# A change to a kernel

A Trainium2 kernel in Tile for eight cores. Each change is traced through the code before it is run; then its result is given, and at the end why.

## The inputs

From the reference program:

~~~python
D_MODEL = 1024
BATCH = 1
SEQ = 2048
DEPTH = 1
CHUNK = 64
Q_BLOCK = 128
EPS = 1e-6
SB_HEADS = 8
SB_HEAD_DIM = 64
SB_WIDTH = SB_HEADS * SB_HEAD_DIM
MLA_HEADS = 8
MLA_NOPE_DIM = 64
MLA_ROPE_DIM = 32
MLA_V_DIM = 64
MLA_Q_LORA = 384
MLA_KV_LORA = 256
MLA_QK_DIM = MLA_NOPE_DIM + MLA_ROPE_DIM
MLA_WIDTH = MLA_HEADS * MLA_V_DIM
ROPE_THETA = 10000.0
N_BRANCH = 2
IN_SPLIT_SIZES = (SB_WIDTH, SB_WIDTH, SB_WIDTH, SB_WIDTH,
                  MLA_Q_LORA, MLA_KV_LORA, MLA_ROPE_DIM, MLA_WIDTH,
                  N_BRANCH * D_MODEL)
IN_COLS = sum(IN_SPLIT_SIZES)
kernel_name = "hybrid_stickbreaking_mla_gated_block"
_drawn_inputs = setup_float32
def setup_float32(seed: int = 0) -> dict:
    key = jax.random.key(0)
    ks = jax.random.split(key, 16)
    f32 = jnp.float32
    def nrm(k, shape, fan_in):
        return jax.random.normal(k, shape, f32) * (fan_in ** -0.5)
    def gain(k, n):
        return 1.0 + 0.01 * jax.random.normal(k, (DEPTH, n), f32)
    return {
        "x": jax.random.normal(ks[0], (BATCH, SEQ, D_MODEL), f32),
        "norm_in_g": gain(ks[1], D_MODEL),
        "w_in": nrm(ks[2], (DEPTH, D_MODEL, IN_COLS), D_MODEL),
        "b_gate": 0.1 * jax.random.normal(ks[3], (DEPTH, N_BRANCH * D_MODEL), f32),
        "q_norm_g": gain(ks[4], MLA_Q_LORA),
        "w_q_up": nrm(ks[5], (DEPTH, MLA_Q_LORA, MLA_HEADS * MLA_QK_DIM), MLA_Q_LORA),
        "kv_norm_g": gain(ks[6], MLA_KV_LORA),
        "w_kv_up": nrm(ks[7], (DEPTH, MLA_KV_LORA, MLA_HEADS * (MLA_NOPE_DIM + MLA_V_DIM)), MLA_KV_LORA),
        "w_o_sb": nrm(ks[8], (DEPTH, SB_WIDTH, D_MODEL), SB_WIDTH),
        "w_o_mla": nrm(ks[9], (DEPTH, MLA_WIDTH, D_MODEL), MLA_WIDTH),
        "w_out": nrm(ks[10], (DEPTH, D_MODEL, D_MODEL), D_MODEL),
        "norm_f_g": 1.0 + 0.01 * jax.random.normal(ks[11], (D_MODEL,), f32),
    }
def setup_float32(seed=0):
    import zlib
    import numpy as np
    out = dict(_drawn_inputs(seed))
    spreads = {}
    factors = {'norm_in_g': 8.0, 'b_gate': 7.292, 'q_norm_g': 8.0, 'kv_norm_g': 8.0, 'norm_f_g': 5.653}
    for name, (base, spread) in spreads.items():
        noise = np.random.default_rng([zlib.crc32(name.encode()), seed]).standard_normal(out[name].shape)
        drawn = base * np.exp(spread * noise) if base else spread * noise
        out[name] = __import__('jax').numpy.asarray(drawn.astype(out[name].dtype))
    for name, factor in factors.items():
        out[name] = (out[name] * factor).astype(out[name].dtype)
    return out
def setup_inputs():
    return {k: jnp.asarray(v).astype(jnp.bfloat16) for k, v in setup_float32(0).items()}
~~~

## The kernel

This version passes the check below.

~~~python
import numpy as np
import ml_dtypes
import concourse.bass as bass
from concourse import mybir
F32 = mybir.dt.float32
BF = mybir.dt.bfloat16
HF = mybir.dt.float16
ALU = mybir.AluOpType
AF = mybir.ActivationFunctionType
AX = mybir.AxisListType
GROUPS = [list(range(8))]
EPS = 1e-6
NEG = -1.0e30
def input_shard_spec():
    return {}
def _rope_table():
    half = 16
    inv = (10000.0 ** (-np.arange(half, dtype=np.float32) / half)).astype(np.float32)
    out = np.zeros((8, 128, 2, 256), np.float32)
    for r in range(8):
        pos = np.concatenate([Q * 512 + r * 64 + np.arange(64) for Q in range(4)]).astype(np.float32)
        ang = inv[:, None] * pos[None, :]
        c, s = np.cos(ang), np.sin(ang)
        for hh in range(4):
            b = hh * 32
            out[r, b:b + 16, 0] = c
            out[r, b + 16:b + 32, 0] = c
            out[r, b:b + 16, 1] = -s
            out[r, b + 16:b + 32, 1] = s
    return out
def _consts():
    c = np.zeros((128, 1344), np.float32)
    c[:, 0:128] = np.eye(128)
    a = np.arange(128)[:, None]
    b = np.arange(128)[None, :]
    c[:, 128:256] = NEG
    key = a // 64 * 64 + (a - 1) % 64
    c[:, 256:384] = np.where(key < b, 0.0, NEG)
    c[0:64, 384:448] = NEG
    c[64:128, 448:512] = NEG
    c[:, 512:640] = np.where(key >= b, 1.0, 0.0)
    c[:, 640:768] = 1.0
    c[:, 960:1088] = np.eye(128, k=1) - np.eye(128)
    c[127, 1088] = 1.0
    c[127, 1216:1344] = 1.0
    c[:, 768:896] = NEG
    c[64:128, 896:960] = NEG
    return c.astype(ml_dtypes.bfloat16)
def kernel(tc, ins, outs):
    nc = tc.nc
    out = outs[0]
    x = ins["x"]
    w_in = ins["w_in"]
    pid = nc.sync.partition_id()
    ET = mybir.EngineType
    class Door:
        def __init__(self, outs_, sems, stream=None):
            self.outs, self.n, self.stream, self.cc = outs_, sems, stream, None
        def send(self, o, i, gather=False):
            if self.cc is None:
                with tc.collective(replica_groups=GROUPS, shared_outs=self.outs, sems=self.n, stream=self.stream) as self.cc:
                    self.sems = list(self.cc.sems)
                    self.go(o, i, gather)
            else:
                self.go(o, i, gather)
        def go(self, o, i, gather):
            s = self.sems.pop(0)
            if gather:
                n = self.cc.remote_dma_broadcast_einops(o, i, remote_sem=s, repeat="R p f -> S p R f")
            else:
                n = self.cc.remote_dma_broadcast_einops(o, i, remote_sem=s, rearrange="R p S f -> S p R f")
            self.cc.wait_inc(s, n, acquire=[o])
    def a2a(*pairs):
        door = Door([o for o, _ in pairs], len(pairs))
        for o, i in pairs:
            door.send(o, i)
    def after(ins_, dep):
        tc.add_manual_dep(ins_.ins, dep.ins.name, mybir.DependencyInfo(mybir.DependencyClass.Sync, mybir.DependencyReason.DATA), reason="queue order of the loads")
    P = tc.sbuf_pool(name="pers", bufs=1)
    man = tc.manual_schedule(engines={ET.PE, ET.Activation, ET.DVE, ET.SP, ET.Pool})
    with P as P, man:
        guard = [tc.psum_pool(name="ps", bufs=1)]
        ps = guard[0].__enter__()
        bank = [ps]
        def zt(name="z", dtype=F32):
            k = len(bank)
            return bank[-1].tile([128, (1024, 512, 512)[k - 1] * (4 // mybir.dt.size(dtype))], dtype, name=name, tag="zkb"[k - 1], bufs=(3, 8, 6)[k - 1])
        def banks(name):
            guard.pop().__exit__(None, None, None)
            guard.append(tc.psum_pool(name=name, bufs=1, reuse_waits="tile"))
            bank.append(guard[0].__enter__())
        def split(z, a):
            return z[:].rearrange("p (a b) -> p a b", a=a)
        cst = P.tile([128, 1344], BF, name="cst")
        ident = cst[:, 0:128]
        tri1 = cst[:, 256:384]
        tri2 = cst[:, 128:384]
        mask_m1 = cst[:, 384:448]
        mask_m2 = cst[:, 448:512]
        upto = cst[:, 512:640]
        allk = cst[:, 640:768]
        shd = cst[:, 960:1088]
        sh0 = cst[:, 1088:1216]
        last = cst[:, 1216:1344]
        identh = P.tile([128, 128], HF, name="identh")
        nhalf = P.tile([128, 1], F32, name="nhalf")
        x_sb = P.tile([128, 2, 1024], BF, name="x_sb")
        xT = P.tile([128, 8, 256], HF, name="xT")
        vecT = P.tile([128, 32], F32, name="vecT")
        nQK = P.tile([128, 2048], HF, name="nQK")
        nKQ = P.tile([128, 2048], HF, name="nKQ")
        vN = P.tile([128, 16, 64], HF, name="vN")
        dV = P.tile([128, 16, 64], HF, name="dV")
        nM = P.tile([97, 2, 2048], HF, name="nM")
        vaug = P.tile([128, 16, 65], HF, name="vaug")
        gsig = P.tile([128, 16, 256], HF, name="gsig")
        silug = P.tile([128, 8, 256], HF, name="silug")
        wgr = P.tile([128, 8, 8, 2, 64], BF, name="wgr", tag="wgr", bufs=1)
        wgl = [P.tile([128, 8, 1024], BF, name="wgl0", tag="wgl0", bufs=1)]
        cd = nc.inline_tensor(_consts(), name="cst_tab")
        rd = nc.inline_tensor(_rope_table(), name="rope_tab")
        win_v = w_in[0].rearrange("(k p) c -> p k c", p=128)
        nc.vector.memset(nhalf[:], -0.5)
        nc.gpsimd.memset(nM[96:97, 1, :], 1.0)
        nc.gpsimd.memset(vaug[:, :, 64:65], 2.0)
        L = {3: P.tile([128, 16, 512], HF, name="L3", tag="L3", bufs=1)}
        def qcols(tile, lo, hi, Q, c0):
            return tile[lo:hi, Q * 512 + c0:(Q + 1) * 512]
        soft_list = [(Q, pr) for Q in (3, 2, 1, 0) for pr in range(2 * Q + 1, -1, -1)]
        def softs(n):
            tiles = []
            for Q, pr in soft_list[:n]:
                z2 = zt("zs") if len(bank) == 1 else None
                for i, (kk, qq, lo) in enumerate(((nKQ, nQK, 0), (nQK, nKQ, 64))):
                    kt = 2 * pr + i
                    c0 = max(0, kt - 4 * Q) * 128
                    z = z2[:, i * 512:(i + 1) * 512] if z2 is not None else zt("zs")[:]
                    nc.tensor.matmul(z[:, c0:512], kk[lo:lo + 64, kt * 128:(kt + 1) * 128], qcols(qq, lo, lo + 64, Q, c0), start=True, stop=kt < 4 * Q)
                    tiles.append((Q, kt, c0, z))
            for Q, kt, c0, z in tiles:
                if kt >= 4 * Q:
                    nc.tensor.matmul(z[:, c0:c0 + 128], ident, tri1, start=False, stop=True)
            for Q, kt, c0, z in tiles:
                nc.scalar.activation(L[Q][:, kt, c0:512], z[:, c0:512], AF.Softplus)
            del soft_list[:n]
        carry = {}
        def gate(i):
            def unit(e):
                z = zt("zg")
                fused = len(bank) == 3
                b = 8 + (0, 2, 1, 3, 0, 0)[i] * 4 + e
                bias = vecT[:, b:b + 1]
                for k in range(8):
                    lw = wgr[:, k, (i - 4) * 4 + e, :, :] if i >= 4 else wgl[i // 2][:, k, ((i % 2) * 4 + e) * 128:((i % 2) * 4 + e + 1) * 128]
                    nc.tensor.matmul(z[:, 0:256], lw, xT[:, k, :], start=(k == 0), stop=(k == 7))
                if i >= 4:
                    nc.vector.tensor_copy(silug[:, (i - 4) * 4 + e, :], z[:, 0:256])
                elif fused:
                    nc.scalar.activation(gsig[:, i * 4 + e, :], z[:, 0:256], AF.Tanh, bias=bias, scale=0.5)
                else:
                    nc.vector.tensor_scalar(gsig[:, i * 4 + e, :], z[:, 0:256], 0.5, bias, ALU.mult, ALU.add)
            return [lambda e=e: unit(e) for e in range(4)]
        def sums(Q, kt):
            Lq, nk = L[Q], 4 * Q + 4
            if kt == nk - 1:
                carry[Q, kt] = None
            elif kt == nk - 2:
                carry[Q, kt] = (Lq[:, nk - 1, 256:512], 256)
            else:
                s = P.tile([128, 512], HF, name="s", tag="s", bufs=14)
                eng = nc.gpsimd if len(bank) == 3 and Q == 2 else nc.vector
                if kt == nk - 3:
                    eng.memset(s[:, 0:256], 0.0)
                    eng.tensor_tensor(s[:, 256:512], Lq[:, nk - 1, 256:512], Lq[:, nk - 2, 256:512], ALU.add)
                else:
                    eng.tensor_tensor(s[:], carry[Q, kt + 1][0], Lq[:, kt + 1, :], ALU.add)
                carry[Q, kt] = (s[:], 0)
        order = [(Q, kt) for Q in (2, 0, 1) for kt in range(4 * Q + 3, -1, -1)]
        done = [0]
        def soft_ready(Q, kt):
            return all((Q, pr) not in soft_list for pr in range((kt + 1) // 2, 2 * Q + 2))
        def more(n, lim):
            for _ in range(n):
                if done[0] < min(lim, len(order)) and soft_ready(*order[done[0]]):
                    sums(*order[done[0]])
                    done[0] += 1
        def mix(u, v):
            keyed = [((i + 0.5) / len(l), j, f) for j, l in enumerate((u, v)) for i, f in enumerate(l)]
            return [f for _, _, f in sorted(keyed, key=lambda t: t[:2])]
        def pace(units, slots):
            for _ in range(-(-len(units) // slots)):
                if units:
                    units.pop(0)()
        with tc.sbuf_pool(name="ph1", bufs=1) as S:
            wqk = S.tile([128, 8, 1024], BF, name="wqk", tag="wqk", bufs=1)
            wv = S.tile([128, 8, 512], BF, name="wv", tag="wv", bufs=1)
            wc = S.tile([128, 8, 672], BF, name="wc", tag="wc", bufs=1)
            wqu = S.tile([128, 3, 768], BF, name="wqu")
            wkvu = S.tile([128, 2, 1024], BF, name="wkvu")
            rope = S.tile([128, 2, 256], F32, name="rope")
            vec = S.tile([8, 128], BF, name="vec")
            vec2 = S.tile([32, 128], BF, name="vec2")
            st = S.tile([128, 8], F32, name="st")
            wz = S.tile([128, 512], BF, name="wz")
            nc.vector.memset(wz[:], 0.0)
            zw = zt("zw")
            for i in range(13):
                nc.tensor.matmul(zw[:, 0:512], wz[:, 0:128], wz[:], start=True, stop=True)
            xv = x[0].rearrange("(t h s) d -> h s t d", t=2, h=2)
            for h in range(2):
                nc.sync.dma_start(out=x_sb[h * 64:h * 64 + 64], in_=xv[h, bass.ds(pid * 64, 64)])
            nc.scalar.dma_start(out=cst[:], in_=cd[:, :])
            nc.scalar.dma_start(out=vec[0:8, :], in_=ins["norm_in_g"][0].rearrange("(a b) -> a b", b=128))
            nc.scalar.activation(st[:, 7:8], nhalf[:], AF.Abs_reciprocal_sqrt)
            nc.scalar.dma_start(out=vec2[0:16, :], in_=ins["b_gate"][0].rearrange("(a b) -> a b", b=128))
            nc.scalar.dma_start(out=vec2[16:19, :], in_=ins["q_norm_g"][0].rearrange("(a b) -> a b", b=128))
            nc.scalar.dma_start(out=vec2[19:21, :], in_=ins["kv_norm_g"][0].rearrange("(a b) -> a b", b=128))
            for i in range(2):
                nc.sync.dma_start(out=wqk[:, :, i * 512:(i + 1) * 512], in_=win_v[:, :, i * 512:(i + 1) * 512])
            nc.sync.dma_start(out=wc[:], in_=win_v[:, :, 2048:2720])
            nc.sync.dma_start(out=wqu[:], in_=ins["w_q_up"][0].rearrange("(k p) c -> p k c", p=128))
            nc.sync.dma_start(out=wkvu[:], in_=ins["w_kv_up"][0].rearrange("(k p) c -> p k c", p=128))
            nc.sync.dma_start(out=wv[:], in_=win_v[:, :, 1024:1536])
            nc.sync.dma_start(out=rope[:], in_=rd[bass.ds(pid, 1), :, :, :].rearrange("o p a b -> (o p) a b"))
            sqj = S.tile([128, 2, 1024], BF, name="sqj", tag="sM", bufs=1)
            nc.vector.tensor_copy(identh[:], ident)
            for t in range(2):
                nc.scalar.activation(sqj[:, t, 0:512], x_sb[:, t, 0:512], AF.Square, accum_out=st[:, t:t + 1])
                nc.vector.scalar_tensor_tensor(sqj[:, t, 512:1024], x_sb[:, t, 512:1024], 1.0, x_sb[:, t, 512:1024], ALU.mult, ALU.mult, accum_out=st[:, 2 + t:3 + t])
            vp = ps.tile([128, 2048], BF, name="vp", tag="z", bufs=3)
            nc.tensor.transpose(vp[:, 0:8], vec[0:8, :], cst[0:8, 0:8])
            dg = S.tile([128, 2, 128], HF, name="dg")
            hps = []
            for t in range(2):
                nc.vector.tensor_scalar(st[:, 2 + t:3 + t], st[:, 2 + t:3 + t], 1.0 / 1024, EPS, ALU.mult, ALU.add)
                nc.scalar.activation(st[:, 4 + t:5 + t], st[:, t:t + 1], AF.Abs_reciprocal_sqrt, scale=1.0 / 1024, bias=st[:, 2 + t:3 + t])
                nc.vector.tensor_scalar(dg[:, t, :], identh[:], st[:, 4 + t:5 + t], None, ALU.mult)
                if t == 0:
                    nc.vector.tensor_copy(vecT[:, 0:8], vp[:, 0:8])
                hp = zt("hp")
                hps.append(hp)
                for k in range(8):
                    nc.tensor.matmul(hp[:, k * 128:(k + 1) * 128], x_sb[:, t, k * 128:(k + 1) * 128], dg[:, t, :], start=True, stop=True)
            for t in range(2):
                ts_ = slice(t * 128, (t + 1) * 128)
                nc.vector.tensor_tensor(xT[:, 0:4, ts_], split(hps[t], 8)[:, 0:4], vecT[:, 0:4].unsqueeze(2).to_broadcast([128, 4, 128]), ALU.mult)
                for k in range(4, 8):
                    nc.scalar.activation(xT[:, k, ts_], hps[t][:, k * 128:(k + 1) * 128], AF.Copy, scale=vecT[:, k:k + 1])
            def heads(z, dst, cols, scale=1.0, act=2):
                zz = split(z, 4)
                dv = dst[:, :, cols].rearrange("p (a e) f -> p a e f", e=2)
                for i in range(4):
                    a, e = i // 2 * 2, i % 2
                    o, v = dv[:, a:a + 2, e, :], zz[e * 64:e * 64 + 64, a:a + 2]
                    got = nc.scalar.mul(o, v, scale) if i < act else nc.vector.tensor_scalar_mul(o, v, scale)
                return got
            sQK = S.tile([128, 8, 256], HF, name="sQK")
            for i in range(2):
                z = zt()
                for e in range(4):
                    c0 = (i * 4 + e) * 128
                    for k in range(8):
                        nc.tensor.matmul(z[:, e * 256:(e + 1) * 256], wqk[:, k, c0:c0 + 128], xT[:, k, :], start=(k == 0), stop=(k == 7))
                qk_done = heads(z, sQK[i * 64:(i + 1) * 64], slice(0, 256), 0.125 if i == 0 else 1.0)
            rQK = S.tile([128, 8, 256], HF, name="rQK")
            rKQ = S.tile([128, 8, 256], HF, name="rKQ")
            a2a((rQK[:], sQK[:]), (rKQ[0:64], sQK[64:128]), (rKQ[64:128], sQK[0:64]))
            wg = S.tile([128, 8, 1024], BF, name="wg", tag="wqk", bufs=1)
            for i in range(2):
                d = nc.sync.dma_start(out=wg[:, :, i * 512:(i + 1) * 512], in_=win_v[:, :, (1536, 2720)[i]:(2048, 3232)[i]])
                after(d, qk_done)
            for i in range(2):
                d = nc.sync.dma_start(out=wgl[0][:, :, i * 512:(i + 1) * 512], in_=win_v[:, :, 3232 + i * 1024:3744 + i * 1024])
                after(d, qk_done)
            vp = ps.tile([128, 2048], BF, name="vp2", tag="z", bufs=3)
            nc.tensor.transpose(vp[:, 0:21], vec2[0:21, :], cst[0:21, 0:21])
            nc.vector.tensor_copy(vecT[:, 8:29], vp[:, 0:21])
            nc.vector.tensor_scalar_mul(vecT[:, 8:24], vecT[:, 8:24], 0.5)
            gsc = S.tile([128, 5], F32, name="gsc")
            nc.vector.tensor_scalar_mul(gsc[:, 0:3], vecT[:, 24:27], float(np.sqrt(384.0 / 96.0)))
            nc.vector.tensor_scalar_mul(gsc[:, 3:5], vecT[:, 27:29], 16.0)
            ones = S.tile([128, 128], BF, name="ones")
            nc.vector.memset(ones[:], 1.0)
            wkr = S.tile([128, 8, 64], BF, name="wkr")
            nc.vector.tensor_copy(wkr[:, :, 0:32], wc[:, :, 640:672])
            nc.vector.tensor_copy(wkr[:, :, 32:48], wc[:, :, 656:672])
            nc.vector.tensor_copy(wkr[:, :, 48:64], wc[:, :, 640:656])
            wqr = S.tile([128, 3, 2, 8, 32], BF, name="wqr")
            wqu_v = wqu[:].rearrange("p k (h e) -> p k h e", e=96)
            wqn = S.tile([128, 3, 8, 64], BF, name="wqn")
            wkn = S.tile([128, 2, 8, 64], BF, name="wkn")
            wkv_v = wkvu[:].rearrange("p k (h e) -> p k h e", e=128)
            for j in range(3):
                nc.vector.tensor_copy(wqn[:, j], wqu_v[:, j, :, 0:64])
            for j in range(2):
                nc.vector.tensor_copy(wkn[:, j], wkv_v[:, j, :, 0:64])
            for j in range(3):
                nc.vector.tensor_copy(wqr[:, j, 0, :, :], wqu_v[:, j, :, 64:96])
                nc.vector.tensor_copy(wqr[:, j, 1, :, 0:16], wqu_v[:, j, :, 80:96])
                nc.vector.tensor_copy(wqr[:, j, 1, :, 16:32], wqu_v[:, j, :, 64:80])
            latA, latB = zt("latA"), zt("latB")
            dsts = [latA[:, 0:256], latA[:, 256:512], latA[:, 512:768], latB[:, 0:256], latB[:, 256:512], latA[0:64, 768:1024]]
            sq = S.tile([128, 5, 256], BF, name="sq")
            for j in (0, 1, 2, 5, 3, 4):
                for k in range(8):
                    lw = wkr[:, k, :] if j == 5 else wc[:, k, j * 128:(j + 1) * 128]
                    nc.tensor.matmul(dsts[j], lw, xT[:, k, :], start=(k == 0), stop=(k == 7))
                if j == 2:
                    nc.scalar.activation(sq[:, 0:3, :], latA[:, 0:768].rearrange("p (a b) -> p a b", a=3), AF.Square)
            nc.scalar.activation(sq[:, 3:5, :], latB[:, 0:512].rearrange("p (a b) -> p a b", a=2), AF.Square)
            sM = S.tile([96, 8, 512], HF, name="sM", tag="sM", bufs=1)
            kt1 = S.tile([32, 256], F32, name="kt1")
            kt2 = S.tile([32, 256], F32, name="kt2")
            nc.vector.tensor_tensor(kt1[:], latA[0:32, 768:1024], rope[0:32, 0, :], ALU.mult)
            nc.vector.tensor_tensor(kt2[:], latA[32:64, 768:1024], rope[32:64, 1, :], ALU.mult)
            nc.vector.tensor_tensor(kt1[:], kt1[:], kt2[:], ALU.add)
            for eng, o, i, hi in ((nc.gpsimd, nKQ, rKQ, 0), (nc.vector, nQK, rQK, 0), (nc.gpsimd, nQK, rQK, 1), (nc.vector, nKQ, rKQ, 1)):
                ov = o[hi * 64:hi * 64 + 64].rearrange("p (q r f) -> p q r f", q=4, r=8)
                iv = i[hi * 64:hi * 64 + 64].rearrange("p r (q f) -> p q r f", q=4)
                if eng is nc.vector:
                    eng.tensor_copy(ov, iv)
                else:
                    eng.tensor_copy(ov[:, :, :, 1:64], iv[:, :, :, 0:63])
                    eng.tensor_copy(ov[:, :, :, 0:1], iv[:, :, :, 63:64])
            sV = [S.tile([128, 8, 2, 2, 64], HF, name=f"sV{b}") for b in range(2)]
            def vrows(z, b, t):
                nc.scalar.copy(sV[b][:, :, t, 0, :], z.rearrange("p (a b) -> p a b", a=8))
            def vdup(b):
                nc.gpsimd.tensor_copy(sV[b][0:64, :, :, 1, :], sV[b][64:128, :, :, 0, :])
                nc.gpsimd.tensor_copy(sV[b][64:128, :, :, 1, :], sV[b][0:64, :, :, 0, :])
            def values(b):
                return rVV[:, b], sV[b][:].rearrange("p s t v f -> p s (t v f)")
            zv = [ps.tile([128, 512], F32, name=f"zv{t}", tag=("pvs", "pvm")[t], bufs=1) for t in range(2)]
            for t in range(2):
                for k in range(8):
                    nc.tensor.matmul(zv[t][:], xT[:, k, t * 128:(t + 1) * 128], wv[:, k, :], start=(k == 0), stop=(k == 7))
                if t == 0:
                    for b, js in ((0, (0, 1, 2)), (1, (3, 4))):
                        for i, j in enumerate(js):
                            nc.tensor.matmul(latB[:, 512 + b * 256:768 + b * 256], ones[:], sq[:, j, :], start=(i == 0), stop=(i == len(js) - 1))
            cn = S.tile([128, 5, 256], HF, name="cn")
            inv = S.tile([128, 2, 256], F32, name="inv")
            nc.vector.tensor_scalar(inv[:, 0, :], latB[:, 512:768], 384.0 * EPS, None, ALU.add)
            nc.vector.tensor_scalar(inv[:, 1, :], latB[:, 768:1024], 256.0 * EPS, None, ALU.add)
            nc.scalar.activation(inv[:], inv[:], AF.Abs_reciprocal_sqrt)
            for j in (3, 4, 0, 1, 2):
                nc.vector.scalar_tensor_tensor(cn[:, j, :], dsts[j], gsc[:, j:j + 1], inv[:, 0 if j < 3 else 1, :], ALU.mult, ALU.mult)
            for t in range(2):
                vrows(zv[t][:], 0, t)
            nc.gpsimd.tensor_copy(sM[64:96, :, 256:512], kt1[:].unsqueeze(1).to_broadcast([32, 8, 256]))
            vdup(0)
            z = zt()
            for t in range(2):
                for j in range(2):
                    nc.tensor.matmul(z[:, t * 512:(t + 1) * 512], cn[:, 3 + j, t * 128:(t + 1) * 128], wkv_v[:, j, :, 64:128], start=(j == 0), stop=(j == 1))
            for t in range(2):
                vrows(z[:, t * 512:(t + 1) * 512], 1, t)
            vdup(1)
            z = zt()
            for e in range(4):
                for j in range(2):
                    nc.tensor.matmul(z[:, e * 256:(e + 1) * 256], wkn[:, j, e * 2:e * 2 + 2, :], cn[:, 3 + j, :], start=(j == 0), stop=(j == 1))
            heads(z, sM[0:64], slice(256, 512))
            softs(1)
            z = zt()
            for v in range(2):
                for q4 in range(2):
                    for j in range(3):
                        o = (v * 2 + q4) * 256
                        nc.tensor.matmul(z[:, o:o + 256], wqr[:, j, v, q4 * 4:q4 * 4 + 4, :], cn[:, j, :], start=(j == 0), stop=(j == 2))
            r1 = S.tile([128, 2, 256], HF, name="r1")
            r2 = S.tile([128, 2, 256], HF, name="r2")
            zz = split(z, 4)
            nc.vector.tensor_tensor(r1[:], zz[:, 0:2], rope[:, 0, :].unsqueeze(1).to_broadcast([128, 2, 256]), ALU.mult)
            nc.vector.tensor_tensor(r2[:], zz[:, 2:4], rope[:, 1, :].unsqueeze(1).to_broadcast([128, 2, 256]), ALU.mult)
            for i in range(4):
                nc.vector.tensor_tensor(sM[64:96, :, 0:256].rearrange("p (q i) f -> p i q f", i=4)[:, i], r1[i * 32:(i + 1) * 32], r2[i * 32:(i + 1) * 32], ALU.add)
            z = zt()
            for e in range(4):
                for j in range(3):
                    nc.tensor.matmul(z[:, e * 256:(e + 1) * 256], wqn[:, j, e * 2:e * 2 + 2, :], cn[:, j, :], start=(j == 0), stop=(j == 2))
            heads(z, sM[0:64], slice(0, 256), act=3)
            rM = S.tile([96, 8, 512], HF, name="rM", tag="wc", bufs=1)
            rVV = S.tile([128, 2, 8, 256], HF, name="rVV", tag="wv", bufs=1)
            a2a(values(0), values(1), (rM[:], sM[:]))
            for k in range(8):
                nc.gpsimd.tensor_copy(wgr[:, k].rearrange("p h b d -> p b h d"), wg[:, k, :].rearrange("p (b h d) -> p b h d", b=2, h=8))
            def assemble_qk():
                for i in range(2):
                    got = nc.vector.tensor_copy(nM[0:96, i, :].rearrange("p (q r f) -> p q r f", q=4, r=8), rM[:, :, i * 256:(i + 1) * 256].rearrange("p r (q f) -> p q r f", q=4))
                return got
            def assemble_v():
                for b in range(2):
                    rv = rVV[:, b].rearrange("p r (t v f) -> p t v r f", t=2, v=2)
                    for hi in range(2):
                        for par in range(2):
                            o = (vaug[:, :, 0:64] if b else vN[:]).rearrange("p (t q j) f -> p t q j f", t=2, q=2)
                            for t in range(2):
                                nc.gpsimd.tensor_copy(o[hi * 64:hi * 64 + 64, t, par], rv[hi * 64:hi * 64 + 64, t, par ^ hi, hi::2, :])
            units = gate(0) + gate(1)
            banks("ps2")
            got = None
            while len(soft_list) > 12:
                softs(min(2, len(soft_list) - 12))
                pace(units, (len(soft_list) - 11) // 2 + 1)
                if got is None and len(soft_list) <= 15:
                    got = assemble_qk()
            assemble_v()
        with tc.sbuf_pool(name="ph2", bufs=1, reuse_waits="tile") as S:
            wgl.append(S.tile([128, 8, 1024], BF, name="wgl1", tag="wgl1", bufs=1))
            for Q in (1, 2, 0):
                L[Q] = S.tile([128, 4 * Q + 4, 512], HF, name=f"L{Q}", tag=f"L{Q}", bufs=1)
            for Q in (2, 1, 0):
                for i in (1, 3):
                    nc.gpsimd.memset(L[Q][:, 4 * Q + i, (i - 1) * 128:i * 128], 0.0)
            wo = S.tile([128, 2, 4, 1024], BF, name="wo")
            gfb = S.tile([128, 512], BF, name="gfb")
            x4 = S.tile([128, 4, 512], BF, name="x4")
            pvs, pvm = {}, {}
            osend = [S.tile([128, 8, 64], BF, name=f"os{t}") for t in range(4)]
            orecv = [S.tile([128, 8, 64], BF, name=f"or{t}") for t in range(4)]
            def tanhs(Q):
                cols = slice(Q * 64, Q * 64 + 64)
                th = S.tile([128, 8, 64], HF, name="th", tag="th", bufs=2)
                def silu():
                    nc.scalar.activation(th[:], silug[:, :, cols], AF.Tanh, scale=0.5)
                def sig():
                    nc.scalar.activation(gsig[:, 0:8, cols], gsig[:, 0:8, cols], AF.Tanh)
                    nc.vector.scalar_tensor_tensor(silug[:, :, cols], th[:], 1.0, silug[:, :, cols], ALU.add, ALU.mult)
                return [silu, sig]
            def diffv():
                for t in range(2):
                    zz = zt("zd")[:]
                    nc.tensor.matmul(zz, shd, vN[:, t * 8:(t + 1) * 8, :], start=True, stop=False)
                    if t == 0:
                        nc.tensor.matmul(zz[:, 64:512], sh0, vN[:, 0:7, :], start=False, stop=True)
                    else:
                        nc.tensor.matmul(zz, sh0, vN[:, 7:15, :], start=False, stop=True)
                    nc.vector.tensor_copy(dV[:, t * 8:(t + 1) * 8], zz.rearrange("p (a b) -> p a b", a=8))
            def sb_tile(Q, pr, i, w):
                kt = 2 * pr + i
                c0 = max(0, kt - 4 * Q) * 128
                z = zt("zb")
                ca = None if Q == 3 else carry[Q, kt]
                nc.tensor.matmul(z[:, c0:512], upto, L[Q][:, kt, c0:512], start=True, stop=ca is None)
                if ca is not None:
                    c1 = max(c0, ca[1])
                    nc.tensor.matmul(z[:, c1:512], allk, ca[0][:, c1 - ca[1]:], start=False, stop=True)
                if Q == 3 and kt > 0:
                    row = L[Q][64:65, kt - 1, c0:512]
                    nc.vector.scalar_tensor_tensor(row, z[0:1, c0:512], 30000.0, row, ALU.min, ALU.add)
                nc.scalar.activation(w[:, i, c0:512], z[:, c0:512], AF.Exp, scale=-1.0)
            def sb_pv(Q, pr, w):
                if Q not in pvs:
                    pvs[Q] = bank[2].tile([128, 512], F32, name="pvs", tag="pvs", bufs=1)[:, 0:256].rearrange("p (a b) -> p a b", a=4)
                for i in (1, 0):
                    kt = 2 * pr + i
                    for j in range(max(0, kt - 4 * Q), 4):
                        nc.tensor.matmul(pvs[Q][:, j, :], w[:, i, j * 128:(j + 1) * 128], dV[:, kt, :], start=(kt == 4 * Q + 3 and j == 3), stop=False)
                        if kt == 0:
                            jt = 4 * Q + j
                            nc.tensor.matmul(pvs[Q][:, j, :], last, vN[:, jt, :], start=False, stop=(j == 3))
            def mla_z(Q, pr):
                diag = pr >= 2 * Q
                p = S.tile([128, 2, 512], BF, name="p", tag="p", bufs=3)
                for i in range(2):
                    kt = 2 * pr + i
                    c0 = max(0, kt - 4 * Q) * 128
                    z = zt("zm")
                    nc.tensor.matmul(z[:, c0:512], nM[:, 1, kt * 128:(kt + 1) * 128], nM[:, 0, Q * 512 + c0:(Q + 1) * 512], start=True, stop=not diag)
                    if diag:
                        nc.tensor.matmul(z[:, c0:c0 + 64], ident, mask_m2, start=False, stop=True)
                    nc.scalar.activation(p[:, i, c0:512], z[:, c0:512], AF.Exp)
                return p
            def mla_pv(Q, pr, p):
                if Q not in pvm:
                    pvm[Q] = bank[2].tile([128, 512], F32, name="pvm", tag="pvm", bufs=1)[:, 0:260].rearrange("p (a b) -> p a b", a=4)
                for i in range(2):
                    kt = 2 * pr + i
                    for j in range(max(0, kt - 4 * Q), 4):
                        nc.tensor.matmul(pvm[Q][:, j, :], p[:, i, j * 128:(j + 1) * 128], vaug[:, kt, :], start=(kt == 0 and j == 0), stop=(kt == 4 * Q + 3))
            def mla_max(Q):
                mc = S.tile([128, 4, 4], F32, name="mc", tag="mc", bufs=2)
                mb = S.tile([128, 4], HF, name="mb", tag="mb", bufs=2)
                wide = 4
                nch = (4 * Q + 4) // wide
                def unit(j, c):
                    n = min(wide, 4 * Q + j + 1 - c * wide)
                    z = zt("zx")
                    for h in range(0, n, 4):
                        m = min(4, n - h)
                        fin = c == nch - 1 and h + 4 >= n
                        nc.tensor.matmul(z[:, h * 128:(h + m) * 128], nM[0:96, 0, (4 * Q + j) * 128:(4 * Q + j + 1) * 128], nM[0:96, 1, (c * wide + h) * 128:(c * wide + h + m) * 128], start=True, stop=not fin)
                        if fin:
                            nc.tensor.matmul(z[:, n * 128 - 64:n * 128], ident, mask_m1, start=False, stop=True)
                    nc.vector.tensor_reduce(mc[:, j, c:c + 1], z[:, 0:n * 128], AX.X, ALU.max)
                def most():
                    nc.vector.tensor_reduce(mb[:], mc[:, :, 0:nch], AX.X, ALU.max)
                def turn():
                    mt = zt("mt")
                    for j in range(4):
                        nc.tensor.matmul(mt[0:1, j * 128:(j + 1) * 128], mb[:, j:j + 1], ident, start=True, stop=True)
                    nc.vector.tensor_scalar_mul(nM[96:97, 0, Q * 512:(Q + 1) * 512], mt[0:1, 0:512], -1.0)
                parts = [(j, c) for j in range(4) for c in range(nch)]
                if Q < 2:
                    return [lambda a=a, b=b: (unit(*a), unit(*b)) for a, b in zip(parts[::2], parts[1::2])] + [most, turn]
                return [lambda a=a: unit(*a) for a in parts] + [most, turn]
            def finish_quad(Q):
                ob = S.tile([128, 4, 128], BF, name="ob", tag="ob", bufs=2)
                rec = S.tile([128, 4, 1], F32, name="rec", tag="rec", bufs=2)
                nc.vector.reciprocal(rec[:], pvm[Q][:, :, 64:65])
                nc.vector.tensor_scalar_mul(ob[:, :, 0:64], pvs[Q], 0.5)
                nc.vector.tensor_tensor(ob[:, :, 64:128], pvm[Q][:, :, 0:64], rec[:].to_broadcast([128, 4, 64]), ALU.mult)
                def turn():
                    tr = zt("tr", BF)
                    for j in range(4):
                        nc.tensor.transpose(tr[:, j * 128:(j + 1) * 128], ob[:, j, :], ident)
                    nc.vector.tensor_copy(osend[Q][:], tr[:, 0:512].rearrange("p (a b) -> p a b", a=8))
                    door_o.send(orecv[Q][:], osend[Q][:])
                return turn
            class Final:
                def __init__(self, Q):
                    self.Q = Q
                    self.cols = slice(Q * 64, Q * 64 + 64)
                    self.og = S.tile([128, 2, 4, 64], BF, name="og", tag="og", bufs=2)
                    self.mT = S.tile([128, 8, 64], BF, name="mT", tag="mT", bufs=2)
                    self.st = S.tile([128, 4], F32, name="st2", tag="st2", bufs=2)
                    self.tt = [S.tile([128, 8, 64], BF, name=f"tt{h}", tag=f"tt{h}", bufs=2) for h in range(2)]
                def gated(self):
                    for br in range(2):
                        b = slice(br * 64, br * 64 + 64)
                        for par in range(2):
                            nc.vector.tensor_tensor(self.og[par * 64:par * 64 + 64, br], orecv[self.Q][b, par::2, :], silug[b, par::2, self.cols], ALU.mult)
                def y(self, h):
                    z = zt("y")
                    for br in range(2):
                        for c in range(4):
                            for hp in range(4):
                                o = (br * 4 + c) * 64
                                nc.tensor.matmul(z[:, o:o + 64], wo[:, br, hp, (h * 4 + c) * 128:(h * 4 + c + 1) * 128], self.og[:, br, hp, :], start=(hp == 0), stop=(hp == 3))
                    t = self.tt[h]
                    nc.vector.scalar_tensor_tensor(t[:], gsig[:, h * 8:h * 8 + 8, self.cols], 1.0, z[:, 0:512].rearrange("p (a f) -> p a f", a=8), ALU.add, ALU.mult)
                    nc.vector.tensor_tensor(self.mT[:, h * 4:h * 4 + 4, :], t[:, 0:4], t[:, 4:8], ALU.add)
                def project(self, part=None):
                    if part != 1:
                        self.z = zt("zo")
                    for ct in range(8) if part is None else range(part * 4, part * 4 + 4):
                        for half in range(2):
                            nc.tensor.matmul(self.z[half * 64:half * 64 + 64, 0:512], self.mT[:, ct, :], wout[:, ct, half * 512:(half + 1) * 512], start=(ct == 0), stop=(ct == 7))
                    if part == 0:
                        return
                    self.r = S.tile([128, 512], F32, name="r", tag="r", bufs=2)
                    j2 = S.tile([128, 512], BF, name="j2", tag="j2", bufs=1)
                    nc.vector.scalar_tensor_tensor(self.r[:], self.z[:, 0:512], 0.5, x4[:, self.Q, :], ALU.mult, ALU.add)
                    nc.scalar.activation(j2[:], self.r[:], AF.Square, accum_out=self.st[:, 0:1])
                def norm(self):
                    Q, st = self.Q, self.st
                    for a, b in ((0, 64), (64, 0)):
                        nc.vector.tensor_scalar(st[a:a + 64, 1:2], st[b:b + 64, 0:1], 1.0 / 1024, EPS, ALU.mult, ALU.add)
                    nc.vector.scalar_tensor_tensor(st[:, 3:4], st[:, 0:1], 1.0 / 1024, st[:, 1:2], ALU.mult, ALU.add)
                    nc.gpsimd.tensor_tensor(st[:, 2:3], st[:, 3:4], nhalf[:], ALU.pow)
                    self.of = S.tile([128, 512], BF, name="of", tag="of", bufs=2)
                    nc.vector.scalar_tensor_tensor(self.of[:], self.r[:], st[:, 2:3], gfb[:], ALU.mult, ALU.mult)
                def gather(self):
                    Q = self.Q
                    ev = evs[Q]
                    for hp_ in (slice(0, 64), slice(64, 128)) if Q == 1 else (slice(0, 128),):
                        door_f[Q].send(ev[hp_], self.of[hp_], gather=True)
                    for half in range(2):
                        ov = out[0, Q * 512:(Q + 1) * 512, half * 512:(half + 1) * 512].rearrange("(r p) d -> p r d", p=64)
                        nc.sync.dma_start(out=ov, in_=ev[half * 64:half * 64 + 64])
                def units(self):
                    return [self.gated, lambda: self.y(0), lambda: self.y(1), self.project, self.norm, self.gather]
            for i in range(2):
                d = nc.sync.dma_start(out=wgl[1][:, :, i * 512:(i + 1) * 512], in_=win_v[:, :, 3744 + i * 1024:4256 + i * 1024])
                after(d, got)
            for i in range(2):
                d = nc.sync.dma_start(out=wo[:, i], in_=ins[("w_o_sb", "w_o_mla")[i]][0].rearrange("(h p) c -> p h c", p=128))
                after(d, got)
            for half in range(2):
                hp_ = slice(half * 64, half * 64 + 64)
                nc.sync.dma_start(out=gfb[hp_], in_=ins["norm_f_g"][half * 512:(half + 1) * 512].rearrange("(o d) -> o d", o=1).to_broadcast([64, 512]))
                for Q in range(4):
                    nc.sync.dma_start(out=x4[hp_, Q, :], in_=x_sb[(Q % 2) * 64:(Q % 2) * 64 + 64, Q // 2, half * 512:(half + 1) * 512])
            units = mix(mla_max(3), gate(4) + gate(5))
            while soft_list:
                softs(min(2, len(soft_list)))
                pace(units, len(soft_list) // 2 + 1)
            diffv()
            banks("ps3")
            wout = P.tile([128, 8, 1024], BF, name="wout", tag="wgl0", bufs=1)
            nc.sync.dma_start(out=wout[:], in_=ins["w_out"][0].rearrange("(k p) c -> p k c", p=128))
            def pause(n):
                return [lambda: None] * n
            f = {Q: None for Q in range(4)}
            def final(Q):
                f[Q] = Final(Q)
                return f[Q].units()
            work = {
                3: lambda: mix(gate(2) + gate(3), mla_max(2)),
                2: lambda: mix(mla_max(1) + mla_max(0), tanhs(3) + pause(1) + final(3)),
                0: lambda: tanhs(2),
                1: lambda: tanhs(0) + tanhs(1) + pause(2) + final(2)[:3] + final(0)[:1] + [f[2].project, lambda: (f[2].norm(), f[2].gather())],
            }
            def landing(Qs):
                for Q in Qs:
                    evp, evt = {3: (P, "L3"), 2: (S, "L2"), 1: (P, "wgr"), 0: (S, "wgl1")}[Q]
                    evs[Q] = evp.tile([128, 8, 512], BF, name="ev", tag=evt, bufs=1)
                door = Door([evs[Q][:] for Q in Qs], len(Qs) + (0 in Qs), stream="out")
                for Q in Qs:
                    door_f[Q] = door
            evs, door_f = {}, {}
            door_o = Door([o[:] for o in orecv], 4)
            prev = None
            for Q in (3, 2, 0, 1):
                n = 2 * Q + 2
                units = work[Q]()
                slots = 2 * n
                for i in range(n):
                    w = S.tile([128, 2, 512], HF, name="w", tag="w", bufs=3)
                    sb_tile(Q, n - 1 - i, 1, w)
                    if Q < 3:
                        sb_tile(Q, n - 1 - i, 0, w)
                    if prev:
                        sb_pv(prev[0], prev[2], prev[3])
                    pace(units, slots)
                    slots -= 1
                    if Q == 3:
                        sb_tile(Q, n - 1 - i, 0, w)
                    p = mla_z(Q, i)
                    if prev:
                        mla_pv(prev[0], prev[1], prev[4])
                        if prev[0] != Q:
                            units.insert(min(2, len(units)), finish_quad(prev[0]))
                            if Q != 1:
                                landing({2: (3,), 0: (2, 0, 1)}[Q])
                    if Q < 3 or i >= 1:
                        ahead = (0 if Q == 3 else order.index((Q, 2 * (n - 1 - i)))) + 11
                        more(max(0, min(3, ahead - done[0])), 40)
                    pace(units, slots)
                    slots -= 1
                    prev = (Q, i, n - 1 - i, w, p)
            sb_pv(1, 0, prev[3])
            mla_pv(1, 3, prev[4])
            turn = finish_quad(1)
            f[1] = Final(1)
            f[0].y(0)
            turn()
            f[0].y(1)
            f[0].project()
            f[1].gated()
            f[0].norm()
            f[0].gather()
            f[1].y(0)
            f[1].y(1)
            f[1].project()
            f[1].norm()
            f[1].gather()
            guard.pop().__exit__(None, None, None)
~~~

## The check

Each version is built for the chip and then run in the instruction-level simulator with its race detector on. The run must end, and the outputs must be finite and agree with the reference within bounds. A version can fail by a data race, a semaphore race, a deadlock, NaN or inf, wrong values, a read of memory that it has not written, or a refusal by the build. The simulator fills memory that was never written with NaN and refuses most reads of bytes that still belong to an earlier tile. Tile gives a tile its slot at its first write; tiles of one tag take their slots in the order in which the code first writes them, while other ready work may be reordered; a deadlock over slots is found when the kernel is built. The race detector takes semaphore waits and drains, with what follows from them, as order. Queue order serves between TensorE's matmuls and transposes, except in the row-tile case below; on another engine it does not order a compute instruction's write after an earlier compute instruction's read, whatever the distance. It also counts as data races, when nothing orders them, two engines on one PSUM bank and 32-partition quadrant, reads included; two matmuls from different row tiles of one tiling mode into one bank and quadrant; and two Pool instructions in which different Q7 cores both read or both write the same 16 partitions, the cores being counted from each operand's start partition. A wait on an engine's compute instruction covers its earlier compute instructions. Most reads of SBUF or PSUM bytes last written under another tensor's name are refused, padding included.

## Change 1, to the kernel above

~~~diff
--- before.py
+++ after.py
@@ -167,7 +167,7 @@
             elif kt == nk - 2:
                 carry[Q, kt] = (Lq[:, nk - 1, 256:512], 256)
             else:
-                s = P.tile([128, 512], HF, name="s", tag="s", bufs=14)
+                s = P.tile([128, 512], HF, name="s", tag="s", bufs=11)
                 eng = nc.gpsimd if len(bank) == 3 and Q == 2 else nc.vector
                 if kt == nk - 3:
                     eng.memset(s[:, 0:256], 0.0)
@@ -587,6 +587,9 @@
                 softs(min(2, len(soft_list)))
                 pace(units, len(soft_list) // 2 + 1)
             diffv()
+            tot = P.tile([128, 512], F32, name="tot")
+            nc.gpsimd.tensor_reduce(tot[64:65], L[2][:, 11, :], AX.C, ALU.add)
+            nc.gpsimd.tensor_tensor(L[2][64:65, 10, :], L[2][64:65, 10, :], tot[64:65], ALU.add)
             banks("ps3")
             wout = P.tile([128, 8, 1024], BF, name="wout", tag="wgl0", bufs=1)
             nc.sync.dma_start(out=wout[:], in_=ins["w_out"][0].rearrange("(k p) c -> p k c", p=128))
~~~

### Trace

1. Hunks.
 - Hunk 1: tag "s" in pool P goes from `bufs=14` to `bufs=11`; each slot is 512 × 2 = 1024 bytes per partition.
 - Hunk 2: a new P tile `tot`, F32, 2048 bytes per partition. A Pool `tensor_reduce` over AX.C reads `L[2][:, 11, :]` (128 partitions, columns 0 to 511) and writes `tot[64:65]`. A Pool `tensor_tensor` reads `L[2][64:65, 10, :]` and `tot[64:65]` and writes `L[2][64:65, 10, :]`. No PSUM bank is touched.

2. Space. Tag "s" gives back 3 × 1024 = 3072 bytes and `tot` takes 2048. The net change is minus 1024 bytes, so pressure does not rise.

3. Do 11 slots of "s" deadlock? `order` is Q2 (indices 0 to 11), Q0 (12 to 15), Q1 (16 to 23). The first two entries of each quad allocate nothing, so s0 to s9 are indices 2 to 11, s10 and s11 are 14 and 15, and s12 to s17 are 18 to 23.
 - During Q=3, `ahead` is 11, so `done` stops at 11 at most: s0 to s8, nine slots.
 - In Q=2 at trip i, the even tile has index 2i+1 and `done` reaches at most 2i+12. s11 (index 15) needs i = 2 at the earliest. Its slot was held by s0 (index 2), whose last reader among the matmuls is `sb_tile` for kt = 9 at i = 1, already issued.
 - s17 (index 23) reuses s6 (index 8). In Q=0, trip 0 has kt = 2, index 13, so `done` reaches at most 24; s6 was last used in Q=2 at kt = 3, trip 4, before then.
 Every slot's old readers stand before its new writer, so no cycle forms.

4. Are the operands legal? The Trainium skill's GPSIMD page names cross-partition reduction as that engine's work. Both sources and destinations are in SBUF, and `tot` is F32, so the sum is not low precision. Output starting at partition 64 has no prohibition that the Trainium skill states. The second instruction's inputs and output all start on partition 64.

5. Order of the two Pool instructions. Tile sees the read of `tot` after its write and supplies the wait. That matters because queue order on Pool does not order the two instructions. The writes of L[2] by `softs` on ScalarE are likewise tracked under the same tile; the loop `while soft_list` has emptied the list before `diffv()`. No unordered access appears here.

6. Who writes `L[2][:, 11, 0:512]` before the reduce? In `softs`, kt = 11, Q = 2 gives `c0 = max(0, 11 - 8) * 128` = 384, and the activation writes `L[Q][:, kt, c0:512]`, columns 384 to 511. The memset loop has `nc.gpsimd.memset(L[Q][:, 4 * Q + i, (i - 1) * 128:i * 128], 0.0)`; with i = 3 it writes tile 11, columns 256 to 383. Columns 0 to 255 of tile 11 have no writer.

7. Could another line cover them? `carry[Q, kt] = (Lq[:, nk - 1, 256:512], 256)` reads only from 256. For kt = 9, `sums` zeroes `s[:, 0:256]` and adds only columns 256 to 511 of tiles 11 and 10. `sb_tile` reads from `c0`. The original code therefore avoids columns 0 to 255 everywhere, and nothing fills them. The reduce reads all 512.

8. Same question for `L[2][64:65, 10, :]`. kt = 10 gives c0 = 256, so columns 256 to 511 are written, and the memsets touch only tiles 9 and 11. Columns 0 to 255 of tile 10 are unwritten too, and the add reads them.

9. What lies there? L[2] sits in pool "ph2", opened after "ph1" closed with its weights and staging tiles. The bytes are either an earlier tensor's or never written; either kind of read is a failure under the check, and it happens at the first added instruction.

10. A second effect. Row a = 64 stands for key 64 + 63 = 127, so `upto` spreads row 64 of tile 10 to every output. For Q = 2, `sb_tile` still adds `allk` times `carry[2, 10]`, which is tile 11 itself; later carries sum tile 11 and the enlarged tile 10. Tile 11's total is then counted twice for columns 256 to 511, unlike Q = 3, where `ca` is None. Finite but wrong weights would follow even with clean memory.

11. Weighing. The slot cut, space and ordering close. The unwritten columns of step 6 are read on every schedule, before the attention weights of step 10 are formed. The forecast is a refused read of unwritten or stale bytes at the `tensor_reduce`, with wrong values behind it.

Verdict before the run: it reads memory that it has not written, or goes out of bounds (chance of passing: 2 in 100).

### Result

The version read memory that it had not written, or went out of bounds.

~~~text
concourse.bass_interp.WorkerFailure: Worker process crashed during simulation: 1 (exit code 1), 2 (exit code 1), 3 (exit code 1), 4 (exit code 1), 5 (exit code 1), 6 (exit code 1), 7 (exit code 1), 8 (exit code 1)
Worker 1 raised RuntimeError: Attempt to read data for sbuf tensor L2_674 (id: 59) accessed memory that's potentially conflicting with
- wqu_130 (line 198, id: 26)
(The other workers' errors are in this exception's `raised`, and on stderr.)
~~~

## Trying a fix

Step 6 found it: the first Pool read of `L2_674` (id 59) meets bytes of `wqu_130` (line 198, id 26), ph1's `wqu`. Step 8's add repeats the slip. Both need columns 256 to 511; step 10's double count needs carries that take tile 11 only through tile 10.

~~~diff
--- before.py
+++ after.py
@@ -166,5 +166,5 @@
                 carry[Q, kt] = None
             elif kt == nk - 2:
-                carry[Q, kt] = (Lq[:, nk - 1, 256:512], 256)
+                carry[Q, kt] = None if Q == 2 else (Lq[:, nk - 1, 256:512], 256)
             else:
                 s = P.tile([128, 512], HF, name="s", tag="s", bufs=11)
@@ -172,5 +172,8 @@
                 if kt == nk - 3:
                     eng.memset(s[:, 0:256], 0.0)
-                    eng.tensor_tensor(s[:, 256:512], Lq[:, nk - 1, 256:512], Lq[:, nk - 2, 256:512], ALU.add)
+                    if Q == 2:
+                        eng.tensor_copy(s[:, 256:512], Lq[:, nk - 2, 256:512])
+                    else:
+                        eng.tensor_tensor(s[:, 256:512], Lq[:, nk - 1, 256:512], Lq[:, nk - 2, 256:512], ALU.add)
                 else:
                     eng.tensor_tensor(s[:], carry[Q, kt + 1][0], Lq[:, kt + 1, :], ALU.add)
@@ -589,6 +592,6 @@
             diffv()
             tot = P.tile([128, 512], F32, name="tot")
-            nc.gpsimd.tensor_reduce(tot[64:65], L[2][:, 11, :], AX.C, ALU.add)
-            nc.gpsimd.tensor_tensor(L[2][64:65, 10, :], L[2][64:65, 10, :], tot[64:65], ALU.add)
+            nc.gpsimd.tensor_reduce(tot[64:65, 256:512], L[2][:, 11, 256:512], AX.C, ALU.add)
+            nc.gpsimd.tensor_tensor(L[2][64:65, 10, 256:512], L[2][64:65, 10, 256:512], tot[64:65, 256:512], ALU.add)
             banks("ps3")
             wout = P.tile([128, 8, 1024], BF, name="wout", tag="wgl0", bufs=1)
~~~

Columns 256 to 511 of tiles 10 and 11 are all written by `softs` and the memset, so both Pool reads are covered. Tile 11's total then reaches tile 10 through row 64 alone, and later sums through the copied tile 10, once each. Eleven slots and the space still close. The remaining risks are the fp16 rounding of row 64 and Pool writes that start at partition 64 beside the full-width memsets; both weigh less than the closed fault. Chance of passing: 77 in 100.

The patched version passed the check.

The run confirms that the narrowed reads meet only written bytes, with 11 slots and the Pool writes at partition 64 clean; the patched version was not run on a chip. The patch cures the fault and gives up only the summing of columns 0 to 255, which nothing uses. The carry edits were not tested alone, so the double count's effect stays unproven. Zeroing columns 0 to 255 of tiles 10 and 11 would also give those reads a writer.

## Why change 1 failed

The rule comes from the stated check: most reads of bytes that still belong to an earlier tile, this `tensor_reduce`'s among them, are refused, whether or not the value is used. The passing kernel was protected by partial reads: `Lq[:, nk - 1, 256:512]`, and `sb_tile` starting at `c0`. On a chip the refused bytes would do no harm: AX.C sums each column separately, and columns 0 to 255 of `tot` and tile 10 reach no later result. The narrowing of the reads thus answers the check alone; the carry edits are what change values that the kernel uses.

The trace in hindsight. The forecast was right, by the right cause; steps 6 to 8 decided it, and the message settles step 9's alternative: an earlier tensor's bytes. Step 10's double count holds by the code, but columns 256 to 383 of tile 11 are memset to 0.0, so it changes values only in 384 to 511. Recounting step 3 agrees: s11 is index 15, first possible at i = 2, after s0's reader at i = 1. The patched version also keeps `bufs=11`, so the slot doubt is settled. No step rested on left-out lines.

To carry over. When an added instruction reads a whole row of a tile that is filled only from a computed start column, work out that start for the exact tile index and list the writers of every column before it.
